# A change to a kernel

A Trainium2 kernel in raw Bass. Each change is traced through the code before it is run; then its result is given, and at the end why.

## The inputs

From the reference program:

~~~python
D_MODEL = 1024
BATCH = 1
SEQ = 256
DEPTH = 2
CTX_LEN = 256
GRID_W = 64
HEAD_DIM = 64
D_CONV = 256
CONV_W = 3
H_NA = 6
WIN_R_MAX = 8
WIN_C = 16
H_Q = 6
H_KV = 2
WINDOW = 128
BLK_Q = 128
ROPE_BASE = 10000.0
D_NA = H_NA * HEAD_DIM
D_SW = H_Q * HEAD_DIM
D_KV = H_KV * HEAD_DIM
D_MIX = D_CONV + D_NA + D_SW
N_BRANCH = 3
IN_COLS = 3 * D_CONV + 3 * D_NA + D_SW + 2 * D_KV + N_BRANCH * D_MODEL
N_GROUPS = 4
EXP_PER_GROUP = 8
N_EXPERTS = N_GROUPS * EXP_PER_GROUP
TOP_K = 2
D_EXPERT = 256
MOE_BLK = 256
EPS = 1e-6
NEG_INF = -1e30
kernel_name = "hybrid_conv_natten_swa_hmoe_dit"
_drawn_inputs = setup_inputs
def setup_inputs(seed: int = 0) -> dict:
    key = jax.random.key(seed)
    ks = jax.random.split(key, 26)
    f32 = jnp.float32
    def nrm(k, shape, scale):
        return jax.random.normal(k, shape, f32) * scale
    w_branch = jnp.concatenate([
        nrm(ks[12], (DEPTH, D_CONV, D_MODEL), D_CONV ** -0.5),
        nrm(ks[13], (DEPTH, D_NA, D_MODEL), D_NA ** -0.5),
        nrm(ks[14], (DEPTH, D_SW, D_MODEL), D_SW ** -0.5)], axis=1)
    return {
        "x": nrm(ks[0], (BATCH, SEQ, D_MODEL), 1.0),
        "c": nrm(ks[1], (BATCH, D_MODEL), 1.0),
        "ctx": nrm(ks[2], (BATCH, CTX_LEN, D_MODEL), 1.0),
        "c_ctx": nrm(ks[3], (D_MODEL,), 1.0),
        "w_mod": nrm(ks[4], (DEPTH, D_MODEL, 6 * D_MODEL), 0.5 * D_MODEL ** -0.5),
        "b_mod": nrm(ks[5], (DEPTH, 6 * D_MODEL), 0.02),
        "g_attn": 1.0 + nrm(ks[6], (DEPTH, D_MODEL), 0.05),
        "g_ffn": 1.0 + nrm(ks[7], (DEPTH, D_MODEL), 0.05),
        "w_in": nrm(ks[8], (DEPTH, D_MODEL, IN_COLS), D_MODEL ** -0.5),
        "conv_w": nrm(ks[9], (DEPTH, CONV_W, D_CONV), CONV_W ** -0.5),
        "rpb": nrm(ks[10], (DEPTH, H_NA, 2 * WIN_R_MAX - 1, 2 * WIN_C - 1), 0.1),
        "sinks": nrm(ks[11], (DEPTH, H_Q), 0.5),
        "w_branch": w_branch,
        "w_o": nrm(ks[15], (DEPTH, D_MODEL, D_MODEL), D_MODEL ** -0.5),
        "w_rg": nrm(ks[16], (DEPTH, D_MODEL, N_GROUPS), D_MODEL ** -0.5),
        "b_rg": nrm(ks[17], (DEPTH, N_GROUPS), 0.01),
        "w_re": nrm(ks[18], (DEPTH, D_MODEL, N_EXPERTS), D_MODEL ** -0.5),
        "b_re": nrm(ks[19], (DEPTH, N_EXPERTS), 0.01),
        "w_e_gate": nrm(ks[20], (DEPTH, N_EXPERTS, D_MODEL, D_EXPERT), D_MODEL ** -0.5),
        "w_e_up": nrm(ks[21], (DEPTH, N_EXPERTS, D_MODEL, D_EXPERT), D_MODEL ** -0.5),
        "w_e_down": nrm(ks[22], (DEPTH, N_EXPERTS, D_EXPERT, D_MODEL), D_EXPERT ** -0.5),
        "g_final": 1.0 + nrm(ks[23], (D_MODEL,), 0.05),
    }
def setup_inputs(seed=0):
    import zlib
    import numpy as np
    out = dict(_drawn_inputs(seed))
    spreads = {}
    factors = {'rpb': 23.741, 'sinks': 40.637, 'b_rg': 28.707, 'b_re': 7.946}
    for name, (base, spread) in spreads.items():
        noise = np.random.default_rng([zlib.crc32(name.encode()), seed]).standard_normal(out[name].shape)
        drawn = base * np.exp(spread * noise) if base else spread * noise
        out[name] = __import__('jax').numpy.asarray(drawn.astype(out[name].dtype))
    for name, factor in factors.items():
        out[name] = (out[name] * factor).astype(out[name].dtype)
    return out
~~~

## The kernel

This version passes the check below. Parts that the changes do not touch are left out, as marked.

~~~python
from contextlib import ExitStack
import numpy as np
import concourse.bass as bass
from concourse import mybir
P = 128
D = 1024
KD = D // P
SEQ, CTX, DEPTH = 256, 256, 2
NTOK = SEQ + CTX
GRID_W, HD, D_CONV, CONV_W = 64, 64, 256, 3
H_NA, WIN_R_MAX, WIN_C = 6, 8, 16
H_Q, H_KV, WINDOW = 6, 2, 128
# ... lines 13 to 29 left out
CW = 256
# ... lines 31 to 40 left out
CAP = 64
# ... lines 42 to 56 left out
def constants():
# ... lines 58 to 83 left out
    c["iota"] = np.tile(np.arange(NE), (P, 1))
    c["iota_q"] = np.tile(np.arange(SEQ), (P, 1))
    c["slot0"] = np.tile(np.arange(NE) * CAP, (P, 1))
    c["thr"] = np.tile(np.arange(1, NBK) * CAP, (P, 1))
# ... lines 88 to 96 stand in the diff
SPARE = [[17, 23, 19], [15, 19, 23, 17, 27, 21, 25, 29]]
SPARE_UP = [[25], [25]]
def weight_stream():
    out = []
    for l in range(DEPTH):
        if l == 0:
            out += [("mod", 0, 4 * sec + j) for _, sec in MODS[:2] for j in range(4)]
        out += [("in", l, c) for c in IN_ORDER]
        out += [("mod", k, 4 * sec + j) for k, sec in MOD_IN[l] for j in range(4)]
# ... lines 106 to 112 stand in the diff
            if p == CHECKED:
                out += down
            if p + 1 < NPAIR:
# ... lines 116 to 121 left out
def pieces(kind, index):
    if kind == "branch":
        return 3
    return PIECES.get((kind, index), 1)
STREAM = weight_stream()
AT = {key: j for j, key in enumerate(STREAM)}
LOADED = []
for _j, (_k, _l, _i) in enumerate(STREAM):
# ... lines 130 to 132 left out
def proj_outputs(l):
    out = []
    for c in IN_ORDER:
        if c in IN_TILES:
            out += [("chan", c, t) for t in enumerate(IN_TILES[c])]
# ... lines 138 to 141 left out
        if c == 6:
            out += [("rope", r, tn) for r, tn in enumerate((T_WQ, T_WQ + 1, T_WQ + 2, T_WK))]
    return out
SPLIT = []
for _l in range(DEPTH):
# ... lines 147 to 152 left out
BRANCH_OF = [b for b, ks in enumerate(BRANCH) for _ in ks]
BRANCH_END = [ks[-1] for ks in BRANCH]
UNITS = KD // KU
UNIT0 = {key: UNITS * n for n, key in enumerate(SPLIT)}
# ... lines 157 to 180 left out
STEPS = [steps(l) for l in range(DEPTH)]
STEP0 = [0, len(STEPS[0])]
QT = [4, 2]
QN = [q * P for q in QT]
QT0 = [0, 4]
# ... lines 186 to 193 left out
def program(nc, t, out):
    ctx = ExitStack()
    with ctx:
# ... lines 197 to 207 left out
        at, C = 0, {}
# ... lines 209 to 220 left out
        modr = sb("modr", [P, DEPTH, 6, CW])
# ... lines 222 to 226 left out
        cond32 = sb("cond32", [P, KD, 32])
        w_router = sb("w_router", [P, KD, NR])
        g_rows = sb("g_rows", [P, DEPTH, CW])
        f_mul = sb("f_mul", [P, KD, 2])
        f_add = sb("f_add", [P, KD, 2])
# ... lines 232 to 285 left out
        S = [att[:, 1032 * b:1032 * b + 1032].rearrange("p (t c) -> p t c", t=2) for b in range(3)]
# ... lines 287 to 296 left out
        both = att[:, 512:640].rearrange("p (t e) -> p t e", t=4)
# ... lines 298 to 305 left out
        banks = ctx.enter_context(nc.psum_tensor("banks", [P, 8, 512], F32))
# ... lines 307 to 309 left out
        small_in = [sem(f"small_in{l}") for l in range(DEPTH)]
        bias_in = sem("bias_in")
        g_rows_in = sem("g_rows_in")
        row_out = {key: sem(f"row_out{key[0]}_{key[1]}") for key in ((0, 2), (0, 5), (1, 2), (1, 5))}
        gate_a_in = [sem(f"gate_a_in{l}") for l in range(DEPTH)]
        gate_f_in = [sem(f"gate_f_in{l}") for l in range(DEPTH)]
        f_cols_done = sem("f_cols_done")
        f_col_ready = sem("f_col_ready")
# ... lines 318 to 333 left out
        mod_out = sem("mod_out")
# ... lines 335 to 379 left out
        upd_ready = sem("upd_ready")
# ... lines 381 to 396 left out
        th_hi_ready = sem("th_hi_ready")
# ... lines 398 to 413 left out
        spill_dma = [sem(f"spill_dma{l}") for l in range(DEPTH)]
        spill_out = [sem(f"spill_out{l}") for l in range(DEPTH)]
        spill_step = [sem(f"spill_step{l}") for l in range(DEPTH)]
# ... lines 417 to 432 left out
        def chunk(key):
            return ring[:, AT[key] % SLOTS, :].rearrange("p (k n) -> p k n", n=CW)
        def mod_chunk(key):
            return ring[:, AT[key] % SLOTS, :].rearrange("p (k n) -> p k n", n=D)
        def landed(eng, key, i=None):
            j = AT[key]
# ... lines 439 to 441 left out
        MS0 = [0, 4, 5, 9, 10]
        HT_OF = [[(True, True)] * KD, [(k // 2 % 2 == 0, k // 2 % 2 == 1) for k in range(KD)]]
        def hT_count(l, k):
# ... lines 445 to 457 stand in the diff
        def unit_read(u):
            kind, l, c = SPLIT[u // UNITS]
            if counted(SPLIT[u // UNITS], u % UNITS):
# ... lines 461 to 467 left out
            return wo_done, 4 * QT0[l] + QT[l] * (c + 1)
        def split_ahead(split, key, following):
            if key:
                for q in range(AHEAD, UNITS):
                    split(key, q)
# ... lines 473 to 475 left out
        X_BANK, H_BANK, G_BANK, U_BANK, Y_BANK = 0, 2, 3, 7, 4
        def stores(n, b):
            return 16 * ((n - b + 1) // 2 - (b if n > NPAIR else 0))
        SUM_BANKS = [slice(0, 3, 2), slice(4, 7, 2), slice(1, 4, 2), slice(5, 8, 2)]
        def out_place(l, what, c, arg):
            if what == "val":
                return vals[:, arg, (c - 6) * CW:(c - 5) * CW], CW
            n = NTOK if arg[1] >= T_NK else QN[l]
            return arena[:, arg[1], 0:n], n
        def small_loads(eng, l):
            for dst, src in (
# ... lines 487 to 492 left out
            ):
                eng.dma_start(dst, src).then_inc(small_in[l], 16)
        def load_rev(eng, l, heads=range(H_NA)):
            for r in range(2):
                for h in heads:
                    off = ((l * H_NA + h) * RPB_R + 5 - r) * RPB_C - 48
                    src = bass.AP(t["rpb"].tensor, off, [[1, GRID_W], [RPB_C, 6], [1, GRID_W]])
                    dst = rev[r * GRID_W:(r + 1) * GRID_W, h * 384:(h + 1) * 384]
                    eng.dma_start(dst.rearrange("p (j c) -> p j c", j=6), src).then_inc(rev_in, 16)
# ... lines 502 to 506 left out
        def _(sp):
# ... lines 508 to 515 left out
            def load(j, i=None, e=None):
                kind, l, c = STREAM[j]
                dst = chunk(STREAM[j])
                if j >= SLOTS:
                    sp.wait_ge(*released(STREAM[j - SLOTS], i))
                done = loaded[j % SLOTS]
                if kind == "mod":
                    sec, j2 = divmod(c, 4)
                    src = t["w_mod"][l].rearrange("(p k) n -> p k n", k=KD)[:, 2 * j2:2 * j2 + 2, sec * D:(sec + 1) * D]
                    sp.dma_start(mod_chunk(STREAM[j]), src).then_inc(done, 16)
                elif kind in ("in", "gate"):
                    src = t["w_in"][l].rearrange("(p k) n -> p k n", k=KD)
                    if kind == "gate":
                        n, b = divmod(c, 3)
                        a = COL_G + b * D + n * CW
                        parts = [(0, a, CW)]
                    elif c <= 5:
                        parts = [(0, c * CW, CW)]
                    elif c == 6:
                        parts = [(0, COL_NV, CW)]
                    elif c == 7:
                        parts = [(0, COL_NV + CW, P), (P, COL_WV, P)]
                    else:
                        heads = [(0, 0), (0, 1), (1, 0), (1, 1)] if c == 8 else [(2, 0), (2, 1)]
                        parts = [(n * HD, COL_WQ + (g * 3 + tt) * HD, HD) for n, (tt, g) in enumerate(heads)]
# ... lines 541 to 543 left out
                    for to, fr, n in parts:
                        sp.dma_start(dst[:, :, to:to + n], src[:, :, fr:fr + n]).then_inc(done, 16)
                elif kind == "branch":
                    w = t["w_branch"][l][:, c * CW:(c + 1) * CW]
                    o2 = D_CONV + D_NA
                    sp.dma_start(dst[:, 0:5, :], w[0:o2].rearrange("(k p) n -> p k n", p=P)).then_inc(done, 16)
                    for g in range(2):
                        rows = w[o2 + g * 3 * HD:o2 + (g + 1) * 3 * HD]
                        sp.dma_start(dst[g * HD:(g + 1) * HD, 5:8, :],
                                     rows.rearrange("(t r) n -> r t n", r=HD)).then_inc(done, 16)
                elif kind == "wo":
                    src = t["w_o"][l].rearrange("(k p) n -> p k n", p=P)[:, :, c * CW:(c + 1) * CW]
                    sp.dma_start(dst, src).then_inc(done, 16)
                else:
                    name = {"eg": "w_e_gate", "eu": "w_e_up", "ed": "w_e_down"}[kind]
                    w = t[name][l, c] if e is None else t[name][l][bass.ds(e, 1)].rearrange("a r n -> (a r) n")
                    sp.dma_start(ring[:, j % SLOTS, :], w.rearrange("(p k) n -> p (k n)", p=P)).then_inc(done, 16)
            def load_spare(l, b):
                if b == 0:
                    sp.wait_ge(branch_done, 24 * (l + 1))
                elif b == 2 and l:
                    sp.wait_ge(xn_dve, 8)
                    sp.wait_ge(xn_act, 8)
                elif b == 2:
                    sp.wait_ge(upd_ready, 4 * QT[0])
                elif b == 5:
                    sp.wait_ge(col_ready, 4)
                elif b == 6:
                    sp.wait_ge(y_gated, QT0[1])
                    sp.wait_ge(th_lo_ready, QT0[1] + QT[1])
# ... lines 574 to 580 stand in the diff
                    src = t["w_e_down"][l, SPARE[l][b]].rearrange("(p k) n -> p k n", k=2)[:, k, :]
                    sp.dma_start(spares[l][b][k], src).then_inc(landing, 16)
            def load_spare_up(l):
                src = t["w_e_up"][l, SPARE_UP[l][0]].rearrange("(p k) n -> p (k n)", p=P)
                sp.dma_start(spare_up, src).then_inc(spare_up_in, 16)
            def spill(l):
                sp.wait_ge(meta_ready, l + 1)
                n_spill = sp.value_load(meta[0:1, 0:1], min_val=0, max_val=SPILL[l])
                with sp.If(n_spill > 0):
                    with sp.Fori(0, SPILL[l]) as b:
                        with sp.If(b < n_spill):
                            e = sp.value_load(meta[0:1, bass.ds(b + 1, 1)], min_val=0, max_val=NE - 1)
                            sp.wait_ge(spill_step[l], b * 12 + 1)
                            for dst, name in ((spill_gu[0], "w_e_gate"), (spill_gu[1], "w_e_up"),
                                              (spill_d, "w_e_down")):
                                w = t[name][l][bass.ds(e, 1)].rearrange("a r n -> (a r) n")
                                sp.dma_start(dst, w.rearrange("(p k) n -> p (k n)", p=P)).then_inc(spill_dma[l], 16)
            for tt in range(4):
                rows = t["x" if tt < 2 else "ctx"][0]
                sp.dma_start(X[:, tt, :], rows[tt % 2 * P:(tt % 2 + 1) * P, :]).then_inc(x_in[tt], 16)
            j = 0
            for l in range(DEPTH):
                if l:
                    load(j)
                    j += 1
                    for tt in range(QT[0]):
                        for c in range(2):
                            sp.wait_ge(got_in[c][tt], 16)
                first = AT[("eg", l, 6)]
                while j < first:
# ... lines 611 to 628 left out
                    if j == AT[("in", 0, 2)]:
                        sp.dma_start(consts[:, P:], t["consts"][:, P:]).then_inc(consts_in, 16)
# ... lines 631 to 643 left out
        def _(pool):
# ... lines 645 to 649 left out
            def mod_bias():
                link(pool.memset(modr[:, :, :, :], 0.0))
                for l in range(DEPTH):
                    for s in range(2):
                        src = t["b_mod"][l].rearrange("(a j n) -> j a n", a=6, j=4)
                        pool.dma_start(modr[s:P:32, l, :, :], src).then_inc(bias_in, 16)
# ... lines 656 to 660 left out
            def rows_out(l, sec):
                pool.wait_ge(mod_out, MOD_AT[(l, sec)] + 1)
# ... lines 663 to 665 left out
            def rows_in(l, sec, dst, landing):
                pool.wait_ge(row_out[(l, sec)], 16 * (2 - l))
                for s in range(2 - l):
                    pool.dma_start(dst[s], mod_rows[l, sec, s].partition_broadcast(P)).then_inc(landing, 16)
# ... lines 670 to 688 left out
            def merge(l):
                n = QN[l]
                pool.wait_ge(pv_done, (STEP0[l] + len(STEPS[l])) // 2)
                pool.wait_ge(y_a_ready, 2 * (l + 1))
                pool.wait_ge(o_ready, (STEP0[l] + len(STEPS[l])) // 2)
# ... lines 694 to 706 left out
            def residual(l):
                for c in range(4):
                    for tt in range(QT[l]):
                        r = c * QT[l] + tt
                        pool.wait_ge(upd_ready, 4 * QT0[l] + r + 1)
# ... lines 712 to 725 left out
            def combine(l):
# ... lines 727 to 730 left out
                for tt in range(QT[l]):
# ... lines 732 to 742 left out
            for l in range(DEPTH):
                conv(l)
                rows_out(l, 2)
                if l:
                    pool.wait_ge(y_gated, QT0[1])
# ... lines 748 to 761 left out
        def _(pe):
            mm, turn = nc.tensor.matmul, nc.tensor.transpose
            def mod(l, sec, j2):
# ... lines 765 to 777 stand in the diff
                pe.wait_ge(f_col_ready, 2 * (l + 1))
                for tt in range(QT[l]):
                    pe.wait_ge(f_x_dve, QT0[l] + tt + 1)
                    pe.wait_ge(f_x_act, QT0[l] + tt + 1)
                    s, b = divmod(tt, 2)
                    for k in range(KD):
                        at = (k % 2) * SEQ + b * P
                        rows = htok[:, tt, k * P:(k + 1) * P] if l else htok[:, tt, k::KD]
                        ins = turn(banks[:, k // 2 * 2 + s, at:at + P], rows, ident)
# ... lines 787 to 799 stand in the diff
                for k in range(KD):
                    for j in range(4):
                        ins = mm(banks[32 * j:32 * j + 32, bank, at + 2 * k:at + 2 * k + 2], modr[:, l, sec, k::KD],
                                 ident[:, 32 * j:32 * j + 2], start=True, stop=True)
                ins.then_inc(cols_done, 1)
            def turn_xn(l, tt, ks):
# ... lines 806 to 810 left out
                for k in ks:
                    at = (k % 2) * SEQ + b * P
                    ins = turn(banks[:, k // 2 * 2 + s, at:at + P], xn[tt][:, k::KD], ident)
                    if b and k % 2:
                        ins.then_inc(h_turned, 1)
            def split_units(key, outs, sides, done, rows=None):
                for q in range(UNITS):
                    u = UNIT0[key] + q
# ... lines 819 to 821 left out
                    for out_ap, where in outs:
                        for kk in range(KU):
                            k = q * KU + kk
                            for p_, (a, b) in enumerate(sides(u % AHEAD, kk, k, where)):
                                ins = mm(out_ap, a, b, start=k == 0 and p_ == 0, stop=k == KD - 1 and p_ == 2)
# ... lines 827 to 839 left out
            def project(l):
                def bank(o):
# ... lines 842 to 897 left out
            def turn_p(l, s):
                on_ctx = STEPS[l][s][2]
# ... lines 900 to 908 left out
            def attend(l, s):
# ... lines 910 to 914 left out
                t0, n = (2, 2) if STEPS[l][s][2] else (0, 4)
                for q in range(n):
                    for e in range(2):
                        family, h, _ = STEPS[l][s + e]
                        v0 = h * HD if family == "na" else D_NA + (h // 3) * HD
                        ins = mm(banks[HD * e:HD * e + HD, O_BANK, 0:2 * P], vals[:, t0 + q, v0:v0 + HD], PT[e][:, q, :],
                                 start=q == 0, stop=q == n - 1)
                ins.then_inc(pv_done, 1)
            def attention(l):
                n = len(STEPS[l])
                for s in range(-1, n + 2):
# ... lines 926 to 933 left out
                        turn_p(l, s - 1)
                    if s % 2 and s + 2 < n:
                        scores(l, s + 1, 1)
# ... lines 937 to 942 stand in the diff
                n = QN[l]
                pe.wait_ge(o_ready, (STEP0[l] + len(STEPS[l])) // 2)
                pe.wait_ge(y_a_ready, 2 * (l + 1))
                def bank(pair, r):
# ... lines 947 to 954 left out
                for pair in range(4):
                    for b in range(3):
                        split_units(("gate", l, 3 * pair + b), [(bank(pair, 2 * b + half), half) for half in range(2)],
                                    chan_sides({0: n, 1: n}), gate_done)
                    for k in range(KD):
                        u = UNIT0[("branch", l, pair)] + k
                        b = BRANCH_OF[k]
                        if k == BRANCH[b][0]:
                            outs = [bank(pair, 6 + 2 * b + half) for half in range(2)]
# ... lines 964 to 966 left out
                        for half in range(2):
                            wh, wl = (w[:, u % AHEAD, 0, half * P:(half + 1) * P] for w in (w_hi, w_lo))
                            for p_, (wt, y) in enumerate(((wh, yh), (wh, yl), (wl, yh))):
                                ins = mm(outs[half], wt, y, start=k == BRANCH[b][0] and p_ == 0,
# ... lines 971 to 975 left out
            def out_proj(l):
                for c in range(4):
                    outs = []
                    for tt in range(QT[l]):
                        r = c * QT[l] + tt
                        if r >= 8:
                            pe.wait_ge(upd_ready, 4 * QT0[l] + r - 7)
                        outs.append((banks[:, r % 8, 0:CW], tt))
                    split_units(("wo", l, c), outs, val_sides, wo_done, (m_lo_ready, 8 * l) if c == 0 else None)
            def route(l):
                n = QN[l]
                for k in range(KD):
# ... lines 988 to 991 left out
                    ins = mm(banks[p0:p0 + NR, 0, 0:n], w_router[:, k, :], hT[k][:, 0:n], start=k < 2, stop=k >= KD - 2)
# ... lines 993 to 995 left out
                for tt in range(QT[l]):
                    for half in range(2):
                        ins = mm(banks[:, 2, tt * NR:(tt + 1) * NR], lgT[half][:, tt * P:(tt + 1) * P], ident[0:NR, 0:NR],
                                 start=half == 0, stop=half == 1)
# ... lines 1000 to 1007 stand in the diff
            def ranks(l):
                pe.wait_ge(pick_ready, l + 1)
                nt = QT[l]
                pairs = both[:, 0:nt, :].rearrange("p t e -> p (t e)")
                mm(banks[:, 1, 0:nt * NE], C["upper"], pairs, start=True, stop=nt == 1)
                for u in range(1, nt):
                    ins = mm(banks[:, 1, u * NE:nt * NE], C["ones"], pairs[:, 0:(nt - u) * NE], start=False, stop=u == nt - 1)
                ins.then_inc(rank_done, 1)
                for u in range(nt):
                    ins = mm(banks[:, 2, 8 * NE:9 * NE], C["ones"], both[:, u, :], start=u == 0, stop=u == nt - 1)
# ... lines 1018 to 1020 left out
            def pick_x(l, picked, k, out):
                for tt in range(QT[l]):
                    for h in (th_hi, th_lo):
                        ins = mm(out, h[:, tt, k * P:(k + 1) * P], picked[:, tt, :],
                                 start=tt == 0 and h is th_hi, stop=tt == QT[l] - 1 and h is th_lo)
                return ins
            def widen(x, bank, ws):
                for k in range(KD):
                    for e, w in enumerate(ws):
                        ins = mm(banks[e * CAP:(e + 1) * CAP, bank, 0:DE], x[:, k, e * CAP:(e + 1) * CAP],
# ... lines 1031 to 1036 left out
            def down(rows, ws, first_half=None):
                for half in range(2):
                    for k in range(2):
                        for e, w in enumerate(ws):
                            ins = mm(banks[e * CAP:(e + 1) * CAP, Y_BANK + half, :], rows[:, k, e * CAP:(e + 1) * CAP],
# ... lines 1042 to 1045 left out
            def slot_of(key):
                return ring[:, AT[key] % SLOTS, :]
# ... lines 1048 to 1064 left out
                    ins = pick_x(l, sel[n % 2], 2 * q + kk, banks[:, X_BANK + q % 2, kk * SEQ:(kk + 1) * SEQ])
                ins.then_inc(xe_turned, 1)
            def first_x(l):
                n = Q0[l]
                nt = QT[l]
                pe.wait_ge(sel_ready, n + 1)
                if l == 0:
# ... lines 1072 to 1080 stand in the diff
                        mm(banks[:, k, 0:SEQ], th_hi[:, tt, k * P:(k + 1) * P], picked[:, tt, :], start=tt == 0, stop=False)
                for tt in range(nt):
                    pe.wait_ge(th_lo_ready, QT0[l] + tt + 1)
                    for k in range(KD):
                        ins = mm(banks[:, k, 0:SEQ], th_lo[:, tt, k * P:(k + 1) * P], picked[:, tt, :], start=False, stop=tt == nt - 1)
# ... lines 1086 to 1131 left out
            def own_sums(l):
                n = E0[l] + NPAIR - 1
                pe.wait_ge(own_t_ready, l + 1)
                for tt in range(QT[l]):
                    at = SUM_BANKS[tt]
# ... lines 1137 to 1188 left out
            def spill(l):
                pe.wait_ge(meta_ready, l + 1)
                n_spill = pe.value_load(meta[0:1, 0:1], min_val=0, max_val=SPILL[l])
                with pe.If(n_spill > 0):
                    pe.wait_ge(y_out, E0[l] + CHECKED)
                    pe.wait_ge(hid_ready, E0[l] + CHECKED + 1)
                    with pe.Fori(0, SPILL[l]) as b:
                        with pe.If(b < n_spill):
                            step = spill_step[l]
                            pe.wait_ge(step, b * 12 + 3)
                            for k in range(KD):
                                at = k % 4 * P
                                ins = pick_x(l, sel_spill, k, banks[:, X_BANK + k // 4, at:at + CAP])
# ... lines 1202 to 1213 left out
            for l in range(DEPTH):
                if l == 0:
                    pe.wait_ge(ident_in, 16)
                    for j2 in range(4):
                        mod(0, 1, j2)
                        if j2 in (1, 2):
                            for tt in (2 * j2 - 2, 2 * j2 - 1):
# ... lines 1221 to 1223 left out
                    for j2 in range(4):
                        mod(0, 0, j2)
# ... lines 1226 to 1231 left out
                    for tt in range(4):
                        turn_xn(1, tt, range(KD))
                project(l)
# ... lines 1235 to 1259 stand in the diff
            seq = [0]
            fn = nc.scalar.activation
            def load_g():
# ... lines 1263 to 1271 left out
            def ffn_squares(l, c):
                for tt in range(QT[l]):
                    act.wait_ge(x_attn, 4 * QT0[l] + c * QT[l] + tt + 1)
                    at = slice(c * CW, (c + 1) * CW)
                    fn(htok[:, tt, at], X[:, tt, at], ACT.Square, accum_out=sq[:, 4 * tt + c:4 * tt + c + 1]).then_inc(f_sq_done, 1)
            def ffn_norm(l):
# ... lines 1278 to 1281 left out
                for tt in range(QT[l]):
# ... lines 1283 to 1289 left out
                act.wait_ge(f_col_ready, 2 * (l + 1))
                for k in range(KD):
                    if HT_OF[l][k][0]:
                        act.wait_ge(h_turned, 2 * N0[m] + k // 2 + 1)
                        fn(hT[k][:, 0:SEQ], banks[:, k // 2 * 2, k % 2 * SEQ:(k % 2 + 1) * SEQ], ACT.Identity,
                           bias=f_add[:, k, 0:1], scale=f_mul[:, k, 0:1]).then_inc(hT_act, 1)
# ... lines 1296 to 1307 left out
            def begin(l):
                key = ("in", l, 0)
# ... lines 1310 to 1329 left out
            def split_w(key, q):
# ... lines 1331 to 1335 left out
                fn(w_hi[:, u % AHEAD, :, :], chunk(key)[:, q * KU:(q + 1) * KU, :], ACT.Copy).then_inc(w_hi_ready, 1)
            def project(l):
                begin(l)
                for ch in IN_ORDER:
                    if ch:
                        split_ahead(split_w, ("in", l, ch), ("in", l, IN_NEXT[ch]) if ch in IN_NEXT else None)
                    for o, (what, c, arg) in enumerate(OUTS[l]):
                        if by_act(o) and c == ch:
                            act.wait_ge(proj_done, l * N_OUT + o + 1)
                            dst, n = out_place(l, what, c, arg)
                            fn(dst, banks[:, o % 8, 0:n], ACT.Copy).then_inc(out_act, 1)
# ... lines 1347 to 1415 left out
            def route(l):
                nt = QT[l]
                if l:
                    act.wait_ge(wo_done, 4 * (QT0[l] + nt))
                    for tt in range(nt):
                        act.wait_ge(f_x_act, QT0[l] + tt + 1)
                        act.wait_ge(f_x_dve, QT0[l] + tt + 1)
                        fn(th_hi[:, tt, :], htok[:, tt, :], ACT.Copy).then_inc(th_hi_ready, 1)
# ... lines 1424 to 1428 left out
                )):
                    act.wait_ge(router_exp_in, 2 * l + r + 1)
                    fn(dst, src, ACT.Exp).then_inc(router_exp, 1)
                    if l == 0:
                        for tt in (2 * r, 2 * r + 1):
# ... lines 1434 to 1437 left out
                            ins.then_inc(th_hi_ready, 1)
# ... lines 1439 to 1540 left out
            for tt in range(2):
                act.wait_ge(x_moe, QT0[1] + tt + 1)
# ... lines 1543 to 1547 left out
            for half in range(2):
                at = slice(512 * half, 512 * half + 512)
                act.wait_ge(fin_ready, 2 + half)
                act.dma_start(out[0, P:2 * P, at], htok[:, 1, at]).then_inc(stored, 16)
            act.wait_ge(stored, 48)
        @block.vector
        def _(dve):
# ... lines 1555 to 1560 left out
            link(v.memset(cond32[:, :, :], 0.0))
            dve.wait_ge(cond_act, 1)
            for s in range(2):
                v.tensor_copy(cond32[:, :, s], cond_s[:, s, :]).then_inc(cond_ready, 1)
            def mod_add(l, sec):
                n = MOD_AT[(l, sec)]
                if n == 0:
# ... lines 1568 to 1574 stand in the diff
                    ins = v.scalar_tensor_tensor(dst, dst, 1.0, g_rows[:, l, :], ALU.add, ALU.mult)
                ins.then_inc(mod_out, 1)
            def mean_square(l, tt):
                dve.wait_ge(sq_done, 4 * l + tt + 1)
# ... lines 1579 to 1586 left out
            def columns(l, sec):
                bank, at = COL_BANK[(l, sec)]
                turned = banks[:, bank, at:at + 2 * KD].rearrange("p (k s) -> p k s", s=2)
# ... lines 1590 to 1599 left out
            def begin(l):
                key = ("in", l, 0)
# ... lines 1602 to 1609 left out
                if l == 0:
                    for q in range(AHEAD):
                        split_w(key, q)
                dve.wait_ge(col_ready, 2 * (l + 1))
                full(0)
                for k in range(1, KD):
                    if k >= AHEAD:
                        split_w(key, k)
# ... lines 1618 to 1621 left out
            def ffn_norm(l):
                m, nt = 2 * l + 1, QT[l]
                dve.wait_ge(f_sq_done, 4 * (QT0[l] + nt))
                link(v.tensor_reduce(stat[:, 0:nt], sq[:, 0:4 * nt].rearrange("p (t c) -> p t c", c=4), AX.X, ALU.add))
# ... lines 1626 to 1639 stand in the diff
                                              X[:, tt, 0:512].rearrange("p (s k) -> p k s", k=KD), r, None, ALU.mult)
                    else:
                        ins = v.tensor_scalar(htok[:, tt, 0:512], X[:, tt, 0:512], r, None, ALU.mult)
                    ins.then_inc(f_x_dve, 1)
                dve.wait_ge(f_col_ready, 2 * (l + 1))
                for k in range(KD):
                    if HT_OF[l][k][1]:
                        n0 = 0 if l else SEQ
                        dve.wait_ge(h_turned, 2 * N0[m] + (0 if l else 4) + k // 2 + 1)
                        v.tensor_scalar(hT[k][:, n0:n0 + SEQ], banks[:, k // 2 * 2 + (0 if l else 1), k % 2 * SEQ:(k % 2 + 1) * SEQ],
                                        f_mul[:, k, n0 // SEQ:n0 // SEQ + 1], f_add[:, k, n0 // SEQ:n0 // SEQ + 1],
                                        ALU.mult, ALU.add).then_inc(hT_dve, 1)
            def rest_rows(l, tiles):
                for tt in tiles:
                    dve.wait_ge(th_hi_ready, QT0[l] + tt + 1)
                    v.tensor_tensor(th_lo[:, tt, :], htok[:, tt, :], th_hi[:, tt, :].bitcast(F32), ALU.subtract).then_inc(th_lo_ready, 1)
            def split_w(key, q):
                u = UNIT0[key] + q
                dve.wait_ge(w_hi_ready, u + 1)
                v.tensor_tensor(w_lo[:, u % AHEAD, :, :], chunk(key)[:, q * KU:(q + 1) * KU, :],
                                w_hi[:, u % AHEAD, :, :].bitcast(F32), ALU.subtract).then_inc(w_lo_ready, 1)
            def project(l):
                begin(l)
                for ch in IN_ORDER:
                    if ch:
                        split_ahead(split_w, ("in", l, ch), ("in", l, IN_NEXT[ch]) if ch in IN_NEXT else None)
                    for o, (what, c, arg) in enumerate(OUTS[l]):
                        if what in ("chan", "val") and c == ch and not by_act(o):
                            dve.wait_ge(proj_done, l * N_OUT + o + 1)
                            dst, n = out_place(l, what, c, arg)
                            v.tensor_copy(dst, banks[:, o % 8, 0:n]).then_inc(out_dve, 1)
# ... lines 1671 to 1700 left out
            def attention(l):
                n = len(STEPS[l])
                if l == 0:
                    dve.wait_ge(yd_zero, ZEROED)
                for s in range(n + 2):
# ... lines 1706 to 1708 left out
                    if s < n:
                        family, h, on_ctx = STEPS[l][s]
# ... lines 1711 to 1725 left out
                            link(v.tensor_copy(buf[:, :, w - 1:w],
                                               sinks_bc[:, h:h + 1].unsqueeze(1).to_broadcast([P, 2, 1])))
                    if s >= 2:
# ... lines 1729 to 1734 stand in the diff
                        if g - 2 >= 2:
                            dve.wait_ge(pv_done, (g - 2) // 2)
                        v.tensor_copy(PT[s % 2][:, 0:k, 0:P], banks[:, 4, 0:k * P].rearrange("p (k q) -> p k q", k=k))\
                            .then_inc(pt_dve, 1)
                    if 0 <= s - 1 < n:
                        b = (s - 1) % 3
                        k = width(l, s - 1) - (STEPS[l][s - 1][0] == "win")
# ... lines 1742 to 1794 left out
            def residual(l):
                dve.wait_ge(gate_a_in[l], 16 * (2 - l))
                for c in range(4):
                    split_ahead(split_w, ("wo", l, c), ("wo", l, c + 1) if c < 3 else None)
                    for tt in range(QT[l]):
                        r = c * QT[l] + tt
                        dve.wait_ge(wo_done, 4 * QT0[l] + r + 1)
                        if r >= 4:
                            dve.wait_ge(x_attn, 4 * QT0[l] + r - 3)
                        v.tensor_tensor(upd[r % 4], banks[:, r % 8, 0:CW], gate_bc[tt // 2][:, c * CW:(c + 1) * CW],
                                        ALU.mult).then_inc(upd_ready, 1)
# ... lines 1806 to 1936 left out
            def row_list(l):
                for half in range(2):
                    at = slice(half * CAP, half * CAP + CAP)
# ... lines 1940 to 1958 left out
            def take_xT(l, d, q, i=None):
# ... lines 1960 to 1963 left out
                if d == 0:
                    at = [banks[:, 2 * q + kk, 0:SEQ] for kk in range(2)]
                else:
                    at = [banks[:, X_BANK + q % 2, kk * SEQ:(kk + 1) * SEQ] for kk in range(2)]
# ... lines 1968 to 2051 left out
            def spill(l):
# ... lines 2053 to 2056 left out
                with dve.If(n_spill > 0):
                    with dve.Fori(0, SPILL[l]) as b:
                        with dve.If(b < n_spill):
# ... lines 2060 to 2068 left out
                            else:
                                for k in range(KD):
                                    at = k % 4 * P
# ... lines 2072 to 2112 left out
            def add_own(l, tt):
                x = X[:, tt, :]
                halves = [(slice(512 * half, 512 * half + 512), banks[:, SUM_BANKS[tt], :][:, half, :]) for half in range(2)]
                dve.wait_ge(own_sum_done, QT0[l] + tt + 1)
                if l:
                    for at, total in halves:
                        ins = v.tensor_tensor(x[:, at], total, x[:, at], ALU.add)
# ... lines 2120 to 2122 left out
                for at, total in halves:
                    ins = v.tensor_tensor(u[:, at], total, gate_bc[tt // 2][:, at], ALU.mult)
# ... lines 2125 to 2131 left out
            for l in range(DEPTH):
                if l == 0:
# ... lines 2134 to 2137 left out
                    mod_add(0, 1)
                    columns(0, 1)
                    mod_add(0, 0)
                    columns(0, 0)
                project(l)
                attention(l)
                gates(l)
                residual(l)
                ffn_norm(l)
# ... lines 2147 to 2159 stand in the diff
                combine()
                for q in range(AHEAD):
                    split_w(("in", 1, 0), q)
# ... lines 2163 to 2192 left out
~~~

## The check

Each version is built for the chip and then run in the instruction-level simulator with its race detector on. The run must end, and the outputs must be finite and agree with the reference within bounds. A version can fail by a data race, a semaphore race, a deadlock, NaN or inf, wrong values, a read of memory that it has not written, or a refusal by the build. The simulator fills memory that was never written with NaN and refuses most reads of bytes that still belong to an earlier tile. The race detector takes semaphore waits and drains, with what follows from them, as order. Queue order serves between TensorE's matmuls and transposes, except in the row-tile case below; on another engine it does not order a compute instruction's write after an earlier compute instruction's read, whatever the distance. It also counts as data races, when nothing orders them, two engines on one PSUM bank and 32-partition quadrant, reads included; two matmuls from different row tiles of one tiling mode into one bank and quadrant; and two Pool instructions in which different Q7 cores both read or both write the same 16 partitions, the cores being counted from each operand's start partition. A wait on an engine's compute instruction covers its earlier compute instructions. Most reads of SBUF or PSUM bytes last written under another tensor's name are refused, padding included.

## Change 1, to the kernel above

~~~diff
--- before.py
+++ after.py
@@ -88,9 +88,8 @@
     c["in_half"] = (p % CAP)[:, None]
     c["row_out"] = p[:, None] + P * np.arange(NPAIR)[None] + NO_ROW
     return np.concatenate([c[n].astype(np.float32) for n in CONST_COLS], axis=1)
-MOD_IN = [[(0, 2), (0, 4), (0, 3)], [(1, 2), (1, 4), (1, 3)]]
-MOD_ROUTE = [[(0, 5), (1, 1), (1, 0)], [(1, 5)]]
-MODS = [(0, 1), (0, 0)] + MOD_IN[0] + MOD_ROUTE[0] + MOD_IN[1] + MOD_ROUTE[1]
+MOD_IN = [[(0, 4), (0, 3), (0, 2), (0, 5), (1, 1), (1, 0)], [(1, 4), (1, 3), (1, 2), (1, 5)]]
+MODS = [(0, 1), (0, 0)] + MOD_IN[0] + MOD_IN[1]
 MOD_AT = {key: n for n, key in enumerate(MODS)}
 IN_ORDER = [0, 1, 2, 3, 4, 5, 8, 9, 6, 7]
 IN_NEXT = dict(zip(IN_ORDER, IN_ORDER[1:]))
@@ -106,7 +105,6 @@
         for n in range(4):
             out += [("gate", l, 3 * n + b) for b in range(3)] + [("branch", l, n)]
         out += [("wo", l, c) for c in range(4)]
-        out += [("mod", k, 4 * sec + j) for k, sec in MOD_ROUTE[l] for j in range(4)]
         out += [(kind, l, e) for kind in ("eg", "eu") for e in (0, 1)]
         for p in range(NPAIR):
             down = [("ed", l, e) for e in (2 * p, 2 * p + 1) if e not in SPARE[l]]
@@ -445,13 +443,12 @@
             return tuple(sum(x[e] for x in HT_OF[l][:k + 1]) + (KD if l else 0) for e in range(2))
         COL_BANK = {(0, 1): (7, 0), (0, 0): (7, 0), (1, 1): (6, 0), (1, 0): (6, 2 * KD)}
         MOD_BANK, O_BANK = 7, 6
-        ROW_BANKS = [(3, 0), (4, 5), (3, 0), (4, 5)]
-        ROUTE_BANK = {(0, 5): 0, (1, 1): 7, (1, 0): 6, (1, 5): 0}
-        def mod_bank(l, sec):
-            return ROUTE_BANK.get((l, sec), MOD_BANK)
+        ROW_BANKS = [(3, 0), (4, 5), (6, 7), (3, 0)]
+        F_COL = {4: 256, 3: 256 + 2 * KD}
+        F_COL_STEP = [8, 5]
+        MOD_STEP = [[0, 1, 2, 3, 4, 5, 6, 7] + [10 + 14 * q // 16 for q in range(16)], [5 * q // 8 for q in range(8)] + [6 + 6 * q // 8 for q in range(8)]]
         def mod_chunks(l, s):
-            n = 4 * len(MOD_IN[l])
-            return range(n * s // len(STEPS[l]), n * (s + 1) // len(STEPS[l]))
+            return [q for q, at in enumerate(MOD_STEP[l]) if at == s]
         E0 = [0, NPAIR]
         Q0 = [0, NQUAD]
         ZEROED = 16 * ROWS_D // P
@@ -574,7 +571,7 @@
                 else:
                     sp.wait_ge(wo_done, 4 * (QT0[l] + QT[l]))
                 if b == 7:
-                    sp.wait_ge(f_cols_done, 4)
+                    sp.wait_ge(f_cols_done, 2)
                     sp.wait_ge(row_out[(1, 5)], 16)
                 landing = spare_in[b] if b < 3 else spare_late_in
                 for k in range(2):
@@ -765,13 +762,16 @@
                 n = MOD_AT[(l, sec)]
                 if n == 0 and j2 == 0:
                     pe.wait_ge(cond_ready, 2)
-                if n and j2 == 0 and (l, sec) not in ROUTE_BANK:
+                if n and j2 == 0:
                     pe.wait_ge(mod_out, n)
+                for m in range(DEPTH):
+                    if j2 == 0 and (l, sec) == MOD_IN[m][2]:
+                        pe.wait_ge(f_col_ready, 2 * (m + 1))
                 landed(pe, ("mod", l, 4 * sec + j2))
                 w = mod_chunk(("mod", l, 4 * sec + j2))
                 for k in (0, 1):
                     for q in range(4):
-                        ins = mm(banks[32 * q:32 * q + 32, mod_bank(l, sec), 0:CW], cond32[:, 2 * j2 + k, :],
+                        ins = mm(banks[32 * q:32 * q + 32, MOD_BANK, 0:CW], cond32[:, 2 * j2 + k, :],
                                  w[:, k, q * CW:(q + 1) * CW], start=j2 == 0 and k == 0, stop=j2 == 3 and k == 1)
                 ins.then_inc(mod_done, 1)
             def turn_h(l):
@@ -787,13 +787,14 @@
                         if b and k % 2:
                             ins.then_inc(h_turned, 1)
             def ffn_columns(l):
-                for sec, bank in ((4, 6), (3, 7)):
-                    pe.wait_ge(mod_out, MOD_AT[(l, sec)] + 1)
+                for sec in (4, 3):
+                    pe.wait_ge(mod_out, MOD_AT[MOD_IN[l][1]] + 1)
                     for k in range(KD):
+                        at = F_COL[sec] + 2 * k
                         for j in range(4):
-                            ins = mm(banks[32 * j:32 * j + 32, bank, 2 * k:2 * k + 2], modr[:, l, sec, k::KD],
+                            ins = mm(banks[32 * j:32 * j + 32, MOD_BANK, at:at + 2], modr[:, l, sec, k::KD],
                                      ident[:, 32 * j:32 * j + 2], start=True, stop=True)
-                    ins.then_inc(f_cols_done, 1)
+                ins.then_inc(f_cols_done, 1)
             def columns(l, sec):
                 bank, at = COL_BANK[(l, sec)]
                 pe.wait_ge(mod_out, MOD_AT[(l, sec)] + 1)
@@ -937,6 +938,10 @@
                     if 0 <= s - 1 < n:
                         for i in mod_chunks(l, s - 1):
                             mod(*MOD_IN[l][i // 4], i % 4)
+                        if s - 1 == F_COL_STEP[l]:
+                            ffn_columns(l)
+                pe.wait_ge(f_col_ready, 2 * (l + 1))
+                pe.wait_ge(mod_out, 2 + len(MOD_IN[0]) + l * len(MOD_IN[1]))
                 pe.wait_ge(s_act, STEP0[l] + n)
                 pe.wait_ge(s_dve, lat_steps(l, n - 1))
             def merge(l):
@@ -1000,8 +1005,8 @@
                 ins.then_inc(lg_done, 1)
             def turn_rows(tiles):
                 for tt in tiles:
-                    if tt >= 2:
-                        pe.wait_ge(th_hi_ready, tt - 1)
+                    if tt == 3:
+                        pe.wait_ge(th_hi_ready, 1)
                     for k in range(KD):
                         ins = turn(banks[:, ROW_BANKS[tt][k // 4], k % 4 * P:(k % 4 + 1) * P], hT[k][:, tt * P:(tt + 1) * P], ident)
                     ins.then_inc(h_rows, 1)
@@ -1072,9 +1077,6 @@
                     pe.wait_ge(th_hi_ready, 3)
                 picked = sel[n % 2]
                 for k in range(KD):
-                    for key in MOD_ROUTE[l][1:]:
-                        if k == ROUTE_BANK[key]:
-                            pe.wait_ge(mod_out, MOD_AT[key] + 1)
                     for tt in range(nt):
                         if k == 0:
                             pe.wait_ge(th_hi_ready, QT0[l] + tt + 1)
@@ -1235,25 +1237,14 @@
                 attention(l)
                 merge(l)
                 out_proj(l)
-                pe.wait_ge(upd_ready, 4 * QT0[l] + 3 * QT[l])
-                for j2 in range(4):
-                    mod(*MOD_ROUTE[l][0], j2)
                 pe.wait_ge(upd_ready, 4 * (QT0[l] + QT[l]))
-                ffn_columns(l)
-                pe.wait_ge(mod_out, MOD_AT[MOD_ROUTE[l][0]] + 1)
                 turn_h(l)
                 route(l)
                 if l == 0:
-                    turn_rows((0, 1))
-                for k, sec in MOD_ROUTE[l][1:2]:
-                    for j2 in range(4):
-                        mod(k, sec, j2)
+                    turn_rows((0, 1, 2))
                 ranks(l)
                 if l == 0:
-                    turn_rows((2, 3))
-                for k, sec in MOD_ROUTE[l][2:]:
-                    for j2 in range(4):
-                        mod(k, sec, j2)
+                    turn_rows((3,))
                 experts(l)
         @block.scalar
         def _(act):
@@ -1568,7 +1559,7 @@
                     dve.wait_ge(bias_in, 16 * 2 * DEPTH)
                 dve.wait_ge(mod_done, 4 * n + 4)
                 dst = modr[:, l, sec, :]
-                ins = v.tensor_tensor(dst, banks[:, mod_bank(l, sec), 0:CW], dst, ALU.add)
+                ins = v.tensor_tensor(dst, banks[:, MOD_BANK, 0:CW], dst, ALU.add)
                 if sec == 4:
                     link(ins)
                     dve.wait_ge(g_rows_in, 16 * 2 * DEPTH)
@@ -1626,14 +1617,8 @@
                 v.tensor_scalar(stat[:, 4:8], stat[:, 0:4], 1.0 / D, EPS, ALU.mult, ALU.add).then_inc(ms_ready, 1)
                 dve.wait_ge(std_ready, MS0[m] + 1)
                 v.reciprocal(stat[:, 12:16], stat[:, 8:12]).then_inc(f_rstd_ready, 1)
-                mod_add(*MOD_ROUTE[l][0])
                 dve.wait_ge(f_rstd_ready, l + 1)
                 for tt in range(nt):
-                    if tt == nt // 2:
-                        for n, (dst, bank) in enumerate(((f_mul, 6), (f_add, 7))):
-                            dve.wait_ge(f_cols_done, 2 * l + n + 1)
-                            v.tensor_copy(dst[:, :, :], banks[:, bank, 0:2 * KD].rearrange("p (k s) -> p k s", s=2))\
-                                .then_inc(f_col_ready, 1)
                     r = stat[:, 12 + tt:13 + tt]
                     if l:
                         ins = v.tensor_scalar(htok[:, tt, :].rearrange("p (k s) -> p k s", k=KD)[:, :, 0:64],
@@ -1729,6 +1714,12 @@
                         for i in mod_chunks(l, s - 2):
                             if i % 4 == 3:
                                 mod_add(*MOD_IN[l][i // 4])
+                        if s - 2 == F_COL_STEP[l]:
+                            dve.wait_ge(f_cols_done, l + 1)
+                            for sec, dst in ((4, f_mul), (3, f_add)):
+                                at = F_COL[sec]
+                                v.tensor_copy(dst[:, :, :], banks[:, MOD_BANK, at:at + 2 * KD].rearrange("p (k s) -> p k s", s=2))\
+                                    .then_inc(f_col_ready, 1)
                     if 0 <= s - 2 < n:
                         k = 2 if STEPS[l][s - 2][2] else 4
                         dve.wait_ge(p_turned, g - 1)
@@ -2147,13 +2138,9 @@
                 if l:
                     rest_rows(1, range(2))
                 route(l)
-                if l == 0:
-                    mod_add(*MOD_ROUTE[0][1])
                 place(l, False)
                 if l == 0:
-                    rest_rows(0, range(2))
-                    mod_add(*MOD_ROUTE[0][2])
-                    rest_rows(0, range(2, 4))
+                    rest_rows(0, range(4))
                 experts(l)
                 if l:
                     continue
~~~

### Trace

1. The diff in order.
 - `MOD_IN` and `MODS` are reordered. `MOD_ROUTE` goes, and the weight stream drops its route part.
 - `ROW_BANKS` changes: tile 2 uses (6,7) and tile 3 uses (3,0). `ROUTE_BANK` goes. `F_COL`, `F_COL_STEP` and `MOD_STEP` arrive.
 - `load_spare` waits `f_cols_done` 2 instead of 4.
 - `mod` always uses bank 7 and gains a `f_col_ready` wait.
 - `ffn_columns` writes bank 7, columns 256 on, with one increment per layer.
 - Attention on PE gains `ffn_columns` and two tail waits.
 - `turn_rows` waits only for tile 3.
 - `first_x` loses the `mod_out` waits.
 - The PE main loop turns rows (0,1,2), then ranks, then (3,).
 - On DVE, `mod_add` reads bank 7, the f column copies move into attention, and the later `mod_add` calls go.

2. Chunk counts. Layer 0 has 6 sections, so 24 chunks. `MOD_STEP[0]` is 0..7, then 10,10,11,12,13,14,15,16,17,17,18,19,20,21,22,23, which makes 24 entries. Layer 1 has 4 sections, so 16 chunks: 0,0,1,1,2,3,3,4, then 6,6,7,8,9,9,10,11. The new spans fit 24 and 12 steps. The builder of `STEPS` is left out, but 6 NA and 6 window heads, with the context ones too in layer 0, give those counts. The order of `MODS` is the order of chunks in the stream and in PE's loop, so `4 * n + 4` of `mod_done` still matches.

3. Can `mod_out` deadlock in attention? In layer 0, (0,3) starts at step 4, PE s=5, and waits `mod_out` 2+1=3. DVE adds (0,4) at s-2=3, that is s=5, from chunks issued by PE s=4. (0,5) starts at step 13, PE s=14, and waits 5. That add is at DVE s=14, before its `p_turned` wait for g-1. Its matmuls were issued by PE s=13. Scores for pair (14,15) are issued at PE s=13 (`if s % 2 ... scores(l, s + 1, 1)`). The last add, step 23, is at DVE s=25, inside `range(n + 2)`. No cycle shows in printed lines. The lines around `turn_p` and Pool's work between `rows_out` and `merge` are left out.

4. Bank 7 during `ffn_columns`. Layer 0 runs it at step 8, PE s=9. It waits `mod_out` at `MOD_AT[(0,3)] + 1` = 4, so DVE has read columns 0:256. Does `start=True` there clear an open group? The PSUM page of the Trainium skill says it clears bits over the whole bank in the quadrants written. Chunk 7 closed its group at step 7 and chunk 8 opens one at step 10, so nothing is open. Layer 1 has step 4 closed, columns at 5, next group at 6. This closes.

5. Is DVE's read of columns 256:288 safe from the next `mod`? DVE waits `f_cols_done` l+1, copies, and increments `f_col_ready` twice. `mod` for `MOD_IN[m][2]`, (0,2) or (1,2), waits 2*(m+1) at j2=0. The copies cover 256:272 and 272:288, inside 512 words. The PE write is followed by the DVE read and then by the PE write, all waited. `f_cols_done` totals 2, which agrees with the new `load_spare` threshold.

6. Tail values. PE waits `mod_out` 2+6=8 for layer 0 and 12 for layer 1, and `MODS` has 12 entries. This takes over from the removed waits on route banks 7, 6 and 0: no modulation read survives attention. `turn_h` and the two `ffn_norm` bodies still wait `f_col_ready` 2*(l+1).

7. `turn_rows` for tile 2 writes banks 6 and 7. Those banks last held `turn_h` output for k=6,7, read by ACT (bank 6) and DVE (bank 7). `route` multiplies `hT[7]`, whose readiness follows those reads; its wait lines are left out, though the data needs them. Tile 3 writes banks 3 and 0 after `th_hi_ready` 1, so tile 0, which used (3,0), is out. Both reuses close.

8. Who uses the row banks next? After `ranks` (banks 1 and 2) and `turn_rows((3,))`, PE enters `experts`, with `first_x(0)`. It waits `sel_ready` and, for layer 0, `pe.wait_ge(th_hi_ready, 3)`. Then for k=0, tt=0 it waits `th_hi_ready` 1 and issues `mm(banks[:, 0, 0:SEQ], th_hi[:, 0, ...], start=True)`. tt=1 waits 2 and tt=2 waits 3, all already met. Only tt=3 waits 4.

9. Which tile occupies bank 0 at that moment? Old table: tile 2 held (3,0) and tile 3 held (4,5). `th_hi_ready` 3 meant tile 2, and so bank 0, was evacuated, and banks 4 and 5 were reached only after the tt=3 wait for 4. New table: tile 3 holds (3,0). Columns k=4..7 of tile 3 lie in bank 0, words 0:512. `th_hi_ready` 3 covers tiles 0, 1 and 2 only. The evacuation of tile 3, which increments to 4, is not covered when bank 0 receives the k=0, tt=0..2 matmuls.

10. Does `sel_ready` close it? The selection follows from `place`, which rests on `rank_done`, and `ranks` is issued before `turn_rows((3,))`. DVE runs `rest_rows(0, range(4))`, with its waits for `th_hi_ready`, only after `place(l, False)`. The place body and the body of ACT's tile copies are left out, but no printed edge from tile 3's copy reaches `sel_ready`. PE queue order keeps the turns ahead of the matmuls, yet says nothing of the engine that reads the bank. The PSUM page says a TensorE write and a ScalarE read on one bank and quadrant must be guarded by bank. The two touch even the same words 0:256.

11. Other banks in `first_x`: k=3 and k=6,7 come after k=0, tt=3 has waited 4, so they are ordered. Bank 0 is the one exposed.

12. Weighing: the modulation move is consistent in banks, counts and waits. The fault met first is in `first_x(0)`: PE overwrites bank 0 after `th_hi_ready` 3 while tile 3's evacuation, which reads bank 0, is signalled only by 4. The detector would be expected to report it whatever the timing. If the overwrite came early, wrong values would follow, but the race ranks first. The forecast is a data race; the remaining doubt is a hidden edge into `sel_ready`.

Verdict before the run: it fails with a data race (chance of passing: 9 in 100).

### Result

The version failed with a data race.

~~~text
PsumBankConflict: PSUM bank conflict (core 0): PE WRITE(banks) and the earlier Activation READ(banks) both use PSUM bank 0, partitions 0-31, and nothing orders them: the earlier instruction is Activation instruction #476 and engine PE is only synchronized with Activation instructions through #472.
Prior Instruction I-10880 : ACT Activation out=[dt.float32r@h_hi_r_set+3584:[[4096, 128], [1, 512]]] in=[dt.float32@banks_set:[[4096, 128], [1, 512]], 0, 1, 0] func=ActivationFunctionType.Copy  update:S[th_hi_ready]++1
Current Instruction I-4387 :  PE Matmult wait:S[th_hi_ready]>=1 out=[dt.float32@banks_set:[[4096, 128], [1, 256]]] in=[dt.float32r@att_r_set+1320:[[5144, 128], [1, 256]], dt.float32r@h_hi_r_set:[[4096, 128], [1, 128]]] start_tensor_calc=True stop_tensor_calc=False tile_size=(128, 128) tile_position=(0, 0) 
~~~

## Trying a fix

Step 9 found this fault. The message's PE Matmult is the k=0, tt=0 write of bank 0, whose own wait is `th_hi_ready` 1; Activation #476 reads that bank for tile 3 (`h_hi` offset 3584 = 3 * 1024 + 512). PE is synchronized through #472 only. `first_x(0)` must wait for count 4.

~~~diff
--- before.py
+++ after.py
@@ -1075,5 +1075,5 @@
                 pe.wait_ge(sel_ready, n + 1)
                 if l == 0:
-                    pe.wait_ge(th_hi_ready, 3)
+                    pe.wait_ge(th_hi_ready, 4)
                 picked = sel[n % 2]
                 for k in range(KD):
~~~

Count 4 is the evacuation of tile 3, so both of its banks, 3 and 0, are free before the first expert matmul. The tt=3 pass already waited for 4 with the turns queued ahead of it, so no new deadlock should arise. Tile 2's banks 6 and 7 are covered too. What remains is that layer 1 may hide a fault: the earlier `f_cols_done` threshold of `load_spare` guards memory whose placement is left out. Chance of passing: 83 in 100.

The patched version passed the check.

The run confirms that waiting for 4 closes the race and that nothing hidden behind it fails, in layer 1 or at the earlier `f_cols_done` threshold; the patched version was not run on a chip. The patch cures the fault and keeps the whole change. It gives up the overlap of the k=0 matmuls for tt=0..2 with tile 3's copy, which was the race itself. The printed code shows no other place to mend.

## Why change 1 failed

The rule is that two engines must not touch one PSUM bank and quadrant unordered; it stands in the message and in the PSUM page of the Trainium skill. Before the change the wait for 3 was enough: tile 2 held `(3, 0)`, and tile 3's `(4, 5)` was reached only after the tt=3 wait for 4. The page reports status 1004 and wrong data when such accesses overlap, so a run on a chip could go wrong too.

The trace in hindsight. The forecast was right. Step 9 decided it, comparing the tile that holds bank 0 with the tiles that `th_hi_ready` 3 covers. Step 10 rested partly on left-out lines, the bodies of `place` and of ScalarE's tile copies; the message settles that doubt, since no edge through `sel_ready` orders the read. Steps 3 and 7 also leaned on left-out lines, around `turn_p` and in `route`. The patched version keeps those parts unchanged, and the simulator found no deadlock or bank conflict there.

To carry over. When a change gives tiles different PSUM banks, recheck each later wait that releases a bank: its count must cover the evacuation of the tile that now holds the bank, not the one that held it before.
